# Order of the tensor engine's work in the stick-breaking attention loop, with added warm-up matmuls in the first trip

A Trainium2 kernel in raw Bass, reviewed for correctness before it was run.

## The reference

~~~python
import math, functools
import jax, jax.numpy as jnp
from jax import lax
import numpy as np
D_MODEL = 1024
BATCH = 1
SEQ = 512
DEPTH = 2
DEC_BATCH = 8
DEC_SEQ = 8
PAST_LEN = 256
PAGE_SIZE = 128
N_A = DEPTH // 2
N_B = DEPTH - N_A
D_FF = ((8 * D_MODEL // 3 + 127) // 128) * 128
P_DIM = 256
H_A = 8
DK = 128
DV = 128
QKV_DIM = H_A * (2 * DK + DV)
PROJ_A = QKV_DIM + H_A * DV + 2 * H_A
CONV_W = 4
CHUNK = 64
H_B = 16
HD_B = D_MODEL // H_B
Q_BLOCK = 128
SB_BIAS_INIT = -8.0
EPS = 1e-6
kernel_name = "yoco_gdn_stickbreaking_macaron_step"
def _rms_norm(x, g):
    xf = x.astype(jnp.float32)
    y = xf * lax.rsqrt(jnp.mean(xf * xf, axis=-1, keepdims=True) + EPS)
    return (y * g.astype(jnp.float32)).astype(x.dtype)
def _l2norm(x):
    return x * lax.rsqrt(jnp.sum(x * x, axis=-1, keepdims=True) + EPS)
def _swiglu(h, w_in, w_out):
    gu = h @ w_in
    gate, up = gu[..., :D_FF], gu[..., D_FF:]
    return (jax.nn.silu(gate) * up) @ w_out
def _gated_delta_chunked(q, k, v, g, beta, s0):
    f32 = jnp.float32
    bsz, t_len, h, dk = q.shape
    dv = v.shape[-1]
    c = min(CHUNK, t_len)
    pad = (-t_len) % c
    q = _l2norm(q.astype(f32)) * (dk ** -0.5)
    k = _l2norm(k.astype(f32))
    v = v.astype(f32)
    g = g.astype(f32)
    beta = beta.astype(f32)
    if pad:
        pw = ((0, 0), (0, pad), (0, 0), (0, 0))
        q, k, v = jnp.pad(q, pw), jnp.pad(k, pw), jnp.pad(v, pw)
        g, beta = jnp.pad(g, pw[:3]), jnp.pad(beta, pw[:3])
    n = (t_len + pad) // c
    def blk(t):
        return jnp.moveaxis(t.reshape((bsz, n, c, h) + t.shape[3:]), 3, 1)
    q, k, v, g, beta = blk(q), blk(k), blk(v), blk(g), blk(beta)
    gc = jnp.cumsum(g, axis=-1)
    incl = jnp.tril(jnp.ones((c, c), dtype=bool))
    strict = jnp.tril(jnp.ones((c, c), dtype=bool), -1)
    diff = gc[..., :, None] - gc[..., None, :]
    decay = jnp.where(incl, jnp.exp(jnp.where(incl, diff, 0.0)), 0.0)
    kb = k * beta[..., None]
    m = jnp.where(strict, jnp.einsum('bhnid,bhnjd->bhnij', kb, k) * decay, 0.0)
    eye = jnp.eye(c, dtype=f32)
    rhs = jnp.concatenate([v * beta[..., None], kb * jnp.exp(gc)[..., None]], axis=-1)
    sol = lax.linalg.triangular_solve(eye + m, rhs, left_side=True, lower=True,
                                      unit_diagonal=True)
    u, w = sol[..., :dv], sol[..., dv:]
    qk = jnp.where(incl, jnp.einsum('bhnid,bhnjd->bhnij', q, k) * decay, 0.0)
    q_dec = q * jnp.exp(gc)[..., None]
    k_dec = k * jnp.exp(gc[..., -1:] - gc)[..., None]
    g_tot = jnp.exp(gc[..., -1])
    def step(s, xs):
        u_n, w_n, qk_n, qd_n, kd_n, gt_n = xs
        v_new = u_n - jnp.einsum('bhck,bhkv->bhcv', w_n, s)
        o_n = (jnp.einsum('bhck,bhkv->bhcv', qd_n, s)
               + jnp.einsum('bhcs,bhsv->bhcv', qk_n, v_new))
        s = s * gt_n[..., None, None] + jnp.einsum('bhck,bhcv->bhkv', kd_n, v_new)
        return s, o_n
    xs = tuple(jnp.moveaxis(t, 2, 0) for t in (u, w, qk, q_dec, k_dec, g_tot))
    s_fin, o = lax.scan(step, s0.astype(f32), xs)
    o = jnp.moveaxis(jnp.moveaxis(o, 0, 2), 1, 3).reshape(bsz, n * c, h, dv)[:, :t_len]
    return o, s_fin
def _gdn_mixer(h, conv_prev, s0, w_in, w_conv, a_log, dt_bias, o_norm, w_out):
    bsz, t_len, _ = h.shape
    proj = h @ w_in
    qkv = proj[..., :QKV_DIM]
    gate = proj[..., QKV_DIM:QKV_DIM + H_A * DV]
    a_in = proj[..., QKV_DIM + H_A * DV:QKV_DIM + H_A * DV + H_A]
    b_in = proj[..., QKV_DIM + H_A * DV + H_A:]
    xp = jnp.concatenate([conv_prev.astype(qkv.dtype), qkv], axis=1)
    conv = xp[:, 0:t_len] * w_conv[0]
    for j in range(1, CONV_W):
        conv = conv + xp[:, j:j + t_len] * w_conv[j]
    conv = jax.nn.silu(conv)
    new_conv = xp[:, t_len:]
    q = conv[..., :H_A * DK].reshape(bsz, t_len, H_A, DK)
    k = conv[..., H_A * DK:2 * H_A * DK].reshape(bsz, t_len, H_A, DK)
    v = conv[..., 2 * H_A * DK:].reshape(bsz, t_len, H_A, DV)
    beta = jax.nn.sigmoid(b_in.astype(jnp.float32))
    g = -jnp.exp(a_log.astype(jnp.float32)) * jax.nn.softplus(
        a_in.astype(jnp.float32) + dt_bias.astype(jnp.float32))
    o, s_new = _gated_delta_chunked(q, k, v, g, beta, s0)
    o = _rms_norm(o.astype(h.dtype), o_norm) * jax.nn.silu(gate.reshape(bsz, t_len, H_A, DV))
    return o.reshape(bsz, t_len, H_A * DV) @ w_out, new_conv, s_new.astype(h.dtype)
def _stick_breaking(q, k, v, bias, q_start):
    f32 = jnp.float32
    t_q = q.shape[1]
    qb = min(Q_BLOCK, t_q)
    scale = HD_B ** -0.5
    bias_f = bias.astype(f32)[None, :, None, None]
    outs = []
    for s0 in range(0, t_q, qb):
        s1 = min(s0 + qb, t_q)
        n_keys = q_start + s1
        kb, vb = k[:, :n_keys], v[:, :n_keys]
        z = jnp.einsum('bqhd,bkhd->bhqk', q[:, s0:s1].astype(f32), kb.astype(f32)) * scale + bias_f
        q_pos = q_start + s0 + jnp.arange(s1 - s0)
        k_pos = jnp.arange(n_keys)
        mask = k_pos[None, :] < q_pos[:, None]
        log_keep = jnp.where(mask, jax.nn.log_sigmoid(-z), 0.0)
        after = lax.cumsum(log_keep, axis=3, reverse=True) - log_keep
        att = jnp.where(mask, jnp.exp(jax.nn.log_sigmoid(z) + after), 0.0)
        outs.append(jnp.einsum('bhqk,bkhd->bqhd', att.astype(v.dtype), vb))
    return jnp.concatenate(outs, axis=1)
def _sb_mixer(h, k_all, v_all, q_start, w_q, bias, w_o):
    bsz, t_len, _ = h.shape
    q = (h @ w_q).reshape(bsz, t_len, H_B, HD_B)
    o = _stick_breaking(q, k_all, v_all, bias, q_start)
    return o.reshape(bsz, t_len, H_B * HD_B) @ w_o
def _trunk(x, p, conv0, rec0, k_past, v_past, w):
    bsz, t_len, _ = x.shape
    q_start = 0 if k_past is None else k_past.shape[1]
    convs, recs = [], []
    k_all = v_all = k_new = v_new = None
    for i in range(DEPTH):
        x = x + 0.5 * _swiglu(_rms_norm(x, w['ffn1_norm'][i]), w['ffn1_w_in'][i], w['ffn1_w_out'][i])
        h = _rms_norm(x, w['mix_norm'][i])
        if i < N_A:
            y, c_new, s_new = _gdn_mixer(h, conv0[i], rec0[i], w['a_w_in'][i], w['a_conv'][i],
                                         w['a_A_log'][i], w['a_dt_bias'][i], w['a_o_norm'][i],
                                         w['a_w_out'][i])
            convs.append(c_new)
            recs.append(s_new)
        else:
            y = _sb_mixer(h, k_all, v_all, q_start, w['b_w_q'][i - N_A], w['b_bias'][i - N_A],
                          w['b_w_o'][i - N_A])
        x = x + y
        x = x + 0.5 * _swiglu(_rms_norm(x, w['ffn2_norm'][i]), w['ffn2_w_in'][i], w['ffn2_w_out'][i])
        x = x + (p[i] @ w['ple_w_in'][i]) * jax.nn.sigmoid(
            _rms_norm(x, w['ple_norm'][i]) @ w['ple_w_gate'][i])
        if i == N_A - 1:
            kv = _rms_norm(x, w['kv_norm']) @ w['w_kv']
            k_new = kv[..., :H_B * HD_B].reshape(bsz, t_len, H_B, HD_B)
            v_new = kv[..., H_B * HD_B:].reshape(bsz, t_len, H_B, HD_B)
            if k_past is None:
                k_all, v_all = k_new, v_new
            else:
                k_all = jnp.concatenate([k_past.astype(k_new.dtype), k_new], axis=1)
                v_all = jnp.concatenate([v_past.astype(v_new.dtype), v_new], axis=1)
    y = _rms_norm(x, w['final_norm'])
    return y, jnp.stack(convs), jnp.stack(recs), k_new, v_new
def setup_inputs(seed: int = 0) -> dict:
    key = jax.random.key(seed)
    keys = iter(jax.random.split(key, 48))
    f32 = jnp.float32
    def nrm(shape, scale=1.0):
        return jax.random.normal(next(keys), shape, f32) * scale
    def gain(shape):
        return 1.0 + 0.02 * jax.random.normal(next(keys), shape, f32)
    n_pages = PAST_LEN // PAGE_SIZE
    n_used = DEC_BATCH * n_pages
    n_phys = n_used + max(1, n_used // 4)
    page_table = jax.random.permutation(next(keys), n_phys)[:n_used].reshape(
        DEC_BATCH, n_pages).astype(jnp.int32)
    dt = jax.random.uniform(next(keys), (N_A, H_A), f32, minval=0.001, maxval=0.1)
    return {
        'x_prompt': nrm((BATCH, SEQ, D_MODEL)),
        'x_sample': nrm((DEC_BATCH, DEC_SEQ, D_MODEL)),
        'cache_k': nrm((n_phys, PAGE_SIZE, H_B, HD_B)),
        'cache_v': nrm((n_phys, PAGE_SIZE, H_B, HD_B)),
        'state_conv': nrm((N_A, DEC_BATCH, CONV_W - 1, QKV_DIM)),
        'state_rec': nrm((N_A, DEC_BATCH, H_A, DK, DV), 0.1),
        'page_table': page_table,
        'p_prompt': nrm((DEPTH, BATCH, SEQ, P_DIM)),
        'p_sample': nrm((DEPTH, DEC_BATCH, DEC_SEQ, P_DIM)),
        'ffn1_norm': gain((DEPTH, D_MODEL)),
        'ffn1_w_in': nrm((DEPTH, D_MODEL, 2 * D_FF), D_MODEL ** -0.5),
        'ffn1_w_out': nrm((DEPTH, D_FF, D_MODEL), D_FF ** -0.5),
        'mix_norm': gain((DEPTH, D_MODEL)),
        'ffn2_norm': gain((DEPTH, D_MODEL)),
        'ffn2_w_in': nrm((DEPTH, D_MODEL, 2 * D_FF), D_MODEL ** -0.5),
        'ffn2_w_out': nrm((DEPTH, D_FF, D_MODEL), D_FF ** -0.5),
        'ple_w_in': nrm((DEPTH, P_DIM, D_MODEL), P_DIM ** -0.5),
        'ple_norm': gain((DEPTH, D_MODEL)),
        'ple_w_gate': nrm((DEPTH, D_MODEL, D_MODEL), D_MODEL ** -0.5),
        'a_w_in': nrm((N_A, D_MODEL, PROJ_A), D_MODEL ** -0.5),
        'a_conv': nrm((N_A, CONV_W, QKV_DIM), CONV_W ** -0.5),
        'a_A_log': jnp.log(jax.random.uniform(next(keys), (N_A, H_A), f32, minval=1.0, maxval=16.0)),
        'a_dt_bias': dt + jnp.log(-jnp.expm1(-dt)),
        'a_o_norm': gain((N_A, DV)),
        'a_w_out': nrm((N_A, H_A * DV, D_MODEL), (H_A * DV) ** -0.5),
        'kv_norm': gain((D_MODEL,)),
        'w_kv': nrm((D_MODEL, 2 * H_B * HD_B), D_MODEL ** -0.5),
        'b_w_q': nrm((N_B, D_MODEL, H_B * HD_B), D_MODEL ** -0.5),
        'b_bias': SB_BIAS_INIT + 0.5 * jax.random.normal(next(keys), (N_B, H_B), f32),
        'b_w_o': nrm((N_B, H_B * HD_B, D_MODEL), (H_B * HD_B) ** -0.5),
        'final_norm': gain((D_MODEL,)),
    }
def reference(x_prompt, x_sample, cache_k, cache_v, state_conv, state_rec, page_table,
              p_prompt, p_sample, ffn1_norm, ffn1_w_in, ffn1_w_out, mix_norm, ffn2_norm,
              ffn2_w_in, ffn2_w_out, ple_w_in, ple_norm, ple_w_gate, a_w_in, a_conv, a_A_log,
              a_dt_bias, a_o_norm, a_w_out, kv_norm, w_kv, b_w_q, b_bias, b_w_o, final_norm):
    w = dict(ffn1_norm=ffn1_norm, ffn1_w_in=ffn1_w_in, ffn1_w_out=ffn1_w_out,
             mix_norm=mix_norm, ffn2_norm=ffn2_norm, ffn2_w_in=ffn2_w_in,
             ffn2_w_out=ffn2_w_out, ple_w_in=ple_w_in, ple_norm=ple_norm,
             ple_w_gate=ple_w_gate, a_w_in=a_w_in, a_conv=a_conv, a_A_log=a_A_log,
             a_dt_bias=a_dt_bias, a_o_norm=a_o_norm, a_w_out=a_w_out, kv_norm=kv_norm,
             w_kv=w_kv, b_w_q=b_w_q, b_bias=b_bias, b_w_o=b_w_o, final_norm=final_norm)
    bp = x_prompt.shape[0]
    conv0_p = [jnp.zeros((bp, CONV_W - 1, QKV_DIM), x_prompt.dtype) for _ in range(N_A)]
    rec0_p = [jnp.zeros((bp, H_A, DK, DV), x_prompt.dtype) for _ in range(N_A)]
    y_prompt, conv_prompt, rec_prompt, k_prompt, v_prompt = _trunk(
        x_prompt, p_prompt, conv0_p, rec0_p, None, None, w)
    db, n_pages = page_table.shape
    k_past = cache_k[page_table].reshape(db, n_pages * cache_k.shape[1], H_B, HD_B)
    v_past = cache_v[page_table].reshape(db, n_pages * cache_v.shape[1], H_B, HD_B)
    conv0_s = [state_conv[i] for i in range(N_A)]
    rec0_s = [state_rec[i] for i in range(N_A)]
    y_sample, conv_sample, rec_sample, k_sample, v_sample = _trunk(
        x_sample, p_sample, conv0_s, rec0_s, k_past, v_past, w)
    return (y_prompt, y_sample, conv_prompt, rec_prompt, k_prompt, v_prompt,
            conv_sample, rec_sample, k_sample, v_sample)
_drawn_inputs = setup_inputs
def setup_inputs(seed=0):
    import zlib
    import numpy as np
    out = dict(_drawn_inputs(seed))
    spreads = {}
    factors = {'cache_k': 6.458,
     'cache_v': 5.067,
     'ffn1_norm': 4.573,
     'ffn2_norm': 6.459,
     'ple_norm': 200.0,
     'a_o_norm': 5.499,
     'kv_norm': 7.838,
     'b_w_q': 5.923,
     'b_bias': 8.0,
     'b_w_o': 3.625,
     'final_norm': 21.015}
    for name, (base, spread) in spreads.items():
        noise = np.random.default_rng([zlib.crc32(name.encode()), seed]).standard_normal(out[name].shape)
        drawn = base * np.exp(spread * noise) if base else spread * noise
        out[name] = __import__('jax').numpy.asarray(drawn.astype(out[name].dtype))
    for name, factor in factors.items():
        out[name] = (out[name] * factor).astype(out[name].dtype)
    return out
~~~

## The kernel before

This version passed the check below.

Parts that the change does not touch are left out, as marked.

~~~python
from contextlib import ExitStack
import concourse.bass as bass
from concourse import mybir
F32 = mybir.dt.float32
F32R = mybir.dt.float32r
I32 = mybir.dt.int32
ALU = mybir.AluOpType
ACT = mybir.ActivationFunctionType
ds = bass.ds
P = 128
NEG_BIG = -1.0e30
SOFTPLUS_CAP = 40.0
EPS = 1e-6
SLOT = 2048
class Step:
    def __init__(self, kind, stats=False, after=None, sums=False, fills=(), layer=0, units=0, ka=0, kb=0, loads=None,
                 view=None, rhs=None, into=None, dst=None, scale=1.0, coef=1.0, end=False, first=0, alone=False):
        self.kind = kind
        self.stats = stats
        self.after = after
        self.sums = sums
        self.fills = fills
# ... lines 23 to 30 left out
def program(nc, A, O):
    _, TP, D = A["x_prompt"].shape
    NB, TD, _ = A["x_sample"].shape
    TS = NB * TD
    T = TP + TS
    HC = T // 2
    C0 = 320
    KD = D // P
    FF = A["ffn1_w_in"].shape[2] // 2
    FT = FF // P
    PK = A["p_prompt"].shape[-1] // P
    QKV = A["a_conv"].shape[-1]
    CT = QKV // P
    HA = A["a_A_log"].shape[-1]
    CW = A["a_conv"].shape[1]
    CP = CW - 1
    DH = P
    PROJ = A["a_w_in"].shape[-1]
    HB = A["b_bias"].shape[-1]
    HD = D // HB
    PT = TP // P
    NT = PT + 1
    NPG = A["page_table"].shape[1]
    NPHYS, PGS = A["cache_k"].shape[:2]
    assert (T, HC, KD, HA, CW, PK, NPG, HD, PGS, TS) == (576, 288, 8, 8, 4, 2, 2, 64, 128, 64) and CT == 3 * HA
    XP = CP + TP + NB * (CP + TD)
    XC = XP - CP
    GROUPS = [(0, KD), (KD, KD), (2 * KD, FT - 2 * KD)]
    AB0 = PROJ - P
    RB = 96
    NR = P - RB
    RA = NR - 2 * HA
    ctx = ExitStack()
    with ctx:
# ... lines 65 to 79 left out
        def sem(name):
            return ctx.enter_context(nc.semaphore(name))
# ... lines 82 to 187 left out
        ps = ctx.enter_context(nc.psum_tensor("ps", [P, 8, 512], F32))
        flat = ps[:].rearrange("p b n -> p (b n)")
        PARTS = ((0, C0), (C0, T))
        TILE = tuple(flat[:, 1024 * m + 512 - C0:1024 * m + 512 - C0 + T] for m in range(2))
        STAT = ps[:, 4:6, 0:HC]
        PIN = flat[:, 3 * 1024 + 512 - C0:3 * 1024 + 512 - C0 + T]
        QUARTERS = (slice(0, P // 2), slice(P // 2, P))
        TOP, BOTTOM = QUARTERS
# ... lines 196 to 282 left out
        EARLY_FILLS = 7
        SETUP_FILLS = 10
# ... lines 285 to 287 left out
        HX, HID, PR = (hx_hi, hx_lo), (hid_hi, hid_lo), (p_hi, p_lo)
# ... lines 289 to 459 left out
        def multiply_pin(pe, s, u, m):
# ... lines 461 to 471 left out
            last.then_inc(pin_done, 1)
        def keep_warm(pe, n, into):
            for _ in range(n):
                nc.tensor.matmul(ps[:, into], ident_r[:], future[:].unsqueeze(1).to_broadcast((P, 4, P)), start=True, stop=True)
# ... lines 476 to 505 left out
        LEVELS = 7
        S_LEVELS = 3
# ... lines 508 to 522 left out
        NG = HA // 2
# ... lines 524 to 561 left out
        C_G, C_B = RA, NR + RA + HA
        C_E, C_S = PT * HA, 2 * PT * HA
        squared = [gates[:, HA // 2 + j] for j in range(4)], [sqb[:, 0], sqb[:, 1], ssum[:], std[:]]
        sum_s, std16 = gates[:, HA - 2], gates[:, HA - 1]
        SQUARE_SUMS = ps[:, 6:8, 0:HC]
# ... lines 567 to 606 left out
        FIRST_SUMS, LAST_SUMS = (0, 1, 4, 5), (2, 3, 6, 7)
        SQUARED = (0, 1, 4, 5, 2, 3, 6, 7)
        o_sums = osq[5]
        O_SUMS = ps[:, 2:6:3, 0:HC]
        S_BANK = (6, 7)
        READ_BANK, ROWS_BANK, OUT_BANK = (6, 6, 6, 2), (7, 7, 7, 5), (6, 6, 6, 2)
        SW = NB * 2 * TD + (NB - 1) * 2 * TD
# ... lines 614 to 633 left out
        AB_ROWS = slice(RB, P)
# ... lines 635 to 640 left out
        def softplus_exp(act):
            R = AB_ROWS
# ... lines 643 to 700 left out
        def log_decays(dve):
            R = AB_ROWS
# ... lines 703 to 869 left out
        def gdn_pool(pool, s):
            def mask(hp, a, level):
                L = lane[a]
# ... lines 873 to 930 left out
        def gdn_act(act, s):
# ... lines 932 to 980 left out
            for hp in range(NG):
# ... lines 982 to 984 left out
                for level in range(1, LEVELS):
                    for a in range(2):
                        act.wait_ge(g["am"], cnt(hp, a, LEVELS - 1, level - 1))
                        Q = BOTTOM if level == LEVELS - 1 else slice(0, P)
# ... lines 989 to 1047 left out
        def gdn_dve(dve, s):
# ... lines 1049 to 1056 left out
            S = slice(0, TS)
# ... lines 1058 to 1163 left out
            for hp in range(NG):
# ... lines 1165 to 1175 left out
                for a in range(2):
                    L = lane[a]
# ... lines 1178 to 1189 left out
                for level in range(1, LEVELS):
                    for a in range(2):
                        L = lane[a]
                        dm, dtm = quarters_of(lane_bank(a, 2)), quarters_of(lane_bank(a, 0))
                        if level < LEVELS - 1:
                            Q = TOP if level == LEVELS - 2 else slice(0, P)
# ... lines 1196 to 1321 left out
        def gdn_pe(pe, s):
# ... lines 1323 to 1397 left out
            def sample_update(q, h):
# ... lines 1399 to 1403 left out
                for half in range(2):
                    R = slice(half * TS // 2, (half + 1) * TS // 2)
# ... lines 1406 to 1416 left out
            def spread_rows(out, p0, c, stop=True):
                R = slice(p0 // 64 * 64, p0 // 64 * 64 + 64)
# ... lines 1419 to 1456 left out
            for hp in range(NG):
# ... lines 1458 to 1488 left out
                for level in range(1, LEVELS):
                    for a in range(2):
                        L = lane[a]
# ... lines 1492 to 1546 left out
                    for a in range(2):
                        L = lane[a]
# ... lines 1549 to 1565 left out
                for a in range(2):
                    L = lane[a]
# ... lines 1568 to 1576 left out
                for i in range(PT):
                    for a in range(2):
                        L = lane[a]
# ... lines 1580 to 1588 left out
                    for a in range(2):
                        L = lane[a]
# ... lines 1591 to 1615 left out
            output_sums(LAST_SUMS, 1)
            keep_warm(pe, 3, 0)
            after(pe, "osums")
            for i in range(NT):
                n = P if i < PT else TS
                last = mm(bank(2)[0:n, HA * i:HA * i + HA], o_sums[:, i * P:i * P + n], e32[:, 0:HA], start=True, stop=True)
            done("o_by_token", last)
            keep_warm(pe, 8, 0)
            after(pe, "orec0", "orec1")
            tr(bank(5)[0:32, 0:P], rs_c[:, 0:PT * HA], ident[:])
            done("o_scale_rows", tr(bank(5)[0:HA, P:P + TS], rs_c[0:TS, PT * HA:], ident[0:TS, 0:TS]))
            keep_warm(pe, 4, 0)
            after(pe, "ilo0", "ilo1", "upd7_s")
            pe.wait_ge(g["ocp"], HA * PT)
# ... lines 1630 to 1634 left out
        NP = HB // 2
        HS = 2 * TS
        PGC = HB * TD
        ZW = 5 * 512
# ... lines 1639 to 1647 left out
        NQ = NP * NB * 2 * TD
# ... lines 1649 to 1684 left out
        O_BANK, K_BANK, PAGE_BANK = 5, 6, 7
        page_banks = [PAGE_BANK] * (NB - 1) + [4]
        BANK_A, BANK_B, BANK_C = (0, 1024), (512, 1536), 2048
        QC = TP // 2
# ... lines 1689 to 1877 left out
        def attend_dve(dve, s):
# ... lines 1879 to 1955 left out
            for n in range(NP - 1):
# ... lines 1957 to 1970 left out
                if n:
                    page_keys(n - 1)
                if n + 1 < NP:
                    far(capped, n + 1, at["zc"])
                if n:
                    k_copy(n, 3)
                else:
                    after(dve, "on")
                    for a in range(2):
                        nc.vector.tensor_copy(o_new[a * HD:(a + 1) * HD].rearrange("p f b t -> p f (b t)"), sample_tiles(a)
                                              ).then_inc(at["new_out"], 1)
                dve.wait_ge(hid_hi_done, s.n["hid"] + n + 1)
                tt(hid_lo[:, n, 0:TP], ps[:, O_BANK], hid_hi[:, n, 0:TP].bitcast(F32), ALU.subtract).then_inc(hid_done, 1)
                if n:
                    page_output(n - 1)
                if n + 1 < NP:
                    far(softplus, n + 1, at["max"])
                if n:
                    page_output_lo(n - 1)
                else:
                    k_copy(n, 1)
                    after(dve, "totn")
                    nc.vector.tensor_copy(new_r[:], ps[:, PAGE_BANK, 0:2 * NB].rearrange("p (b c) -> p b c", c=2)).then_inc(at["new_out"], 1)
                    k_copy(n, 3)
            next_step = plan[plan.index(s) + 1]
            page_capped(NP - 2)
            k_copy(NP - 1, 1)
            page_sums(NP - 2)
            k_copy(NP - 1, 3)
            page_keys(NP - 2)
            page_capped(NP - 1)
            page_sums(NP - 1)
            dve.wait_ge(hid_hi_done, s.n["hid"] + NP)
            tt(hid_lo[:, NP - 1, 0:TP], ps[:, O_BANK], hid_hi[:, NP - 1, 0:TP].bitcast(F32), ALU.subtract).then_inc(hid_done, 1)
            page_output(NP - 2)
            page_keys(NP - 1)
            page_output_lo(NP - 2)
            for m in range(2):
                split_lo(dve, (next_step, 0, 0), m)
            dve.wait_ge(at["o_lo_page"], 2 * (NP - 1))
            page_output(NP - 1)
            page_output_lo(NP - 1)
        def attend_pe(pe, s):
            mm = nc.tensor.matmul
            def tile_cols(f):
                return ps[:, 6 + f // (NP // 2), f % (NP // 2) * HS:(f % (NP // 2) + 1) * HS]
            def new_scores():
                pe.wait_ge(at["q_sample"], 2)
                for f in range(NP):
                    last = mm(tile_cols(f)[0:TS].rearrange("p (h b t) -> p h b t", h=2, t=TD), kT[:, f, TP:T], q_blocks[:, f],
                              start=True, stop=True)
                done("zn", last)
            def new_sums():
                after(pe, "keepn")
                for c in range(2):
                    last = mm(ps[0:TS, 6 + c], tril[0:TS, 0:TS], ls_new[:, c * HB // 2:(c + 1) * HB // 2].rearrange("p h x -> p (h x)"),
                              start=True, stop=True)
                done("rn", last)
            def new_outputs():
                after(pe, "attn")
                for f in range(NP):
                    last = mm(tile_cols(f), v_tok[0:TS, PT, f * P:(f + 1) * P], zb_new[:, 2 * f:2 * f + 2].rearrange("p h x -> p (h x)"),
                              start=True, stop=True)
                done("on", last)
            def k_transposes(n, g):
                if g == 0:
                    pe.wait_ge(k_page_in, 32 * (n + 1))
                pe.wait_ge(k_ev[(g + 1) % 2], 2 * n + (g + 1) // 2)
                for f in range(NP // 2):
                    c0 = (g % 2 * (NP // 2) + f) * P
                    last = nc.tensor.transpose(ps[:, K_BANK, f * P:(f + 1) * P], k_page[g // 2][:, c0:c0 + P], ident[:])
                last.then_inc(at["k_tr"], 1)
            def new_totals(which):
                pe.wait_ge(at["made"], 7)
                for n in which:
                    for c in range(2):
                        last = mm(ps[:, PAGE_BANK, 2 * n + c:2 * n + c + 1], new_cols[:, n, 4 * c:4 * c + 4].rearrange("p f x -> p (f x)"),
                                  ones[0:TS, 0:1], start=True, stop=True)
                return last
            def page_scores(n):
                for m in range(2):
                    pe.wait_ge(k_ev[m], 2 * n + 2)
                if n == NB - 1:
                    pe.wait_ge(at["att"], 5 * (NP - 1) + 1)
                elif n:
                    pe.wait_ge(at["o_sum"], n)
                else:
                    pe.wait_ge(at["new_out"], 3)
                for c in range(2):
                    for j in range(NP // 2):
                        x0 = ((4 * c + j) * NB + n) * 2 * TD
                        last = mm(ps[32 * j:32 * j + 2 * TD, page_banks[n], c * NPG * P:(c + 1) * NPG * P].rearrange("p (g n) -> p g n", n=P),
                                  q_cols[:, x0:x0 + 2 * TD], kT_page[:, :, 4 * c + j], start=True, stop=True)
                last.then_inc(at["z_page"], 1)
            def att_transposes(n):
                pe.wait_ge(at["att_page"], 2 * n + 2)
                for c in range(2):
                    for g in range(NPG):
                        x0 = (c * NPG + g) * P
                        last = nc.tensor.transpose(ps[:, page_banks[n], x0:x0 + P], att_page[n][:, c, g * P:(g + 1) * P], ident[:])
                last.then_inc(at["att_tr"], 1)
            def page_outputs(n):
                if n < NB - 1:
                    pe.wait_ge(v_page_in, 32 * (n + 1))
                else:
                    pe.wait_ge(v_last_in, 32)
                pe.wait_ge(at["att_ev"], n + 1)
                for c in range(2):
                    for g in range(NPG):
                        for j in range(NP // 2):
                            f = 4 * c + j
                            last = mm(ps[32 * j:32 * j + 2 * TD, page_banks[n], c * P:(c + 1) * P],
                                      att_keys[n][:, c, g, 32 * j:32 * j + 2 * TD], (v_page if n < NB - 1 else v_last)[g][:, f * P:(f + 1) * P],
                                      start=g == 0, stop=g == NPG - 1, skip_group_check=True)
                last.then_inc(at["o_page"], 1)
            def o_transposes(n):
                pe.wait_ge(at["o_ev"], n + 1)
                for c in range(2):
                    x0 = (2 + c) * P
                    last = nc.tensor.transpose(ps[:, page_banks[n], x0:x0 + P], o_rows[:, c], ident[:])
                last.then_inc(at["o_tr"], 1)
            def score(n, a, b, first):
                rows_ = slice(a * HD, (a + 1) * HD)
                return mm(keys(scores, a, b), kT[rows_, n, b * P:(b + 1) * P], qT[rows_, n, b * P:TP],
                          start=first, stop=False, skip_group_check=True)
            def hide(first, every):
                part = bank_of(scores, first).rearrange("p (x n) -> p x n", n=P)[:, 0:4:every]
                x = 4 // every + (every == 3)
                mm(part, ident_r[:], future[:].unsqueeze(1).to_broadcast((P, x, P)), start=False, stop=False,
                   skip_group_check=True).then_inc(at["z"], 1)
            def near_scores(n):
                if n:
                    pe.wait_ge(at["att"], 5 * n - 2)
                for b in (1, 3):
                    for a in range(2):
                        score(n, a, b, b == 1)
                score(n, 0, 2, True).then_inc(at["c_first"], 1)
                hide(BANK_B[0], 3)
                hide(BANK_B[1], 3)
                pe.wait_ge(at["c_first"], n + 1)
                score(n, 1, 2, False)
                hide(BANK_C, 2)
            def far_scores(n):
                if n:
                    pe.wait_ge(at["att"], 5 * n)
                for a in range(2):
                    score(n, a, 0, True)
                for a in range(2):
                    hide(BANK_A[a], 4)
            def sums(n, a, b):
                for b2 in range(PT - 1, b, -1):
                    for part in (ls_hi, ls_lo):
                        mm(keys(scores, a, b)[:, (b2 - b) * P:], minus_ones[:], keys(part[:, n % 2], a, b2), start=False, stop=False,
                           skip_group_check=True)
                mm(keys(scores, a, b), minus_tril[:], keys(ls_hi[:, n % 2], a, b), start=False, stop=False, skip_group_check=True)
                return mm(keys(scores, a, b), minus_tril[:], keys(ls_lo[:, n % 2], a, b), start=False, stop=True,
                          skip_group_check=True)
            def weigh(n, b):
                for a in range(2):
                    last = mm(ps[a * HD:(a + 1) * HD, O_BANK, b * P:], v_tok[:, b, n * P + a * HD:n * P + (a + 1) * HD],
                              keys(att, a, b), start=b == PT - 1, stop=b == 0, skip_group_check=True)
                return last
            for m in range(2):
                pe.wait_ge(evac[m], s.n["unit"] if m == 0 else s.n["eb"])
            near_scores(0)
            far_scores(0)
            new_scores()
            pe.wait_ge(at["made"], 5)
            keep_warm(pe, 28, O_BANK)
            for n in range(NP):
                pe.wait_ge(at["lo"], 5 * n + 3)
                sums(n, 0, 2)
                sums(n, 1, 2).then_inc(at["r"], 1)
                if n == 1:
                    k_transposes(0, 3)
                for a in range(2):
                    sums(n, a, 3)
                    sums(n, a, 1).then_inc(at["r"], 1)
                if n:
                    page_scores(n - 1)
                    k_transposes(n, 0)
                if n + 1 < NP:
                    near_scores(n + 1)
                if n:
                    k_transposes(n, 1)
                for a in range(2):
                    pe.wait_ge(at["lo"], 5 * n + 4 + a)
                    sums(n, a, 0).then_inc(at["r"], 1)
                    if n == NP - 1:
                        k_transposes(n, 2 + a)
                if n == 0:
                    new_sums()
                elif n < NP - 1:
                    k_transposes(n, 2)
                pe.wait_ge(hid_done, s.n["hid"] + n)
                pe.wait_ge(at["att"], 5 * n + 3)
                for b in (3, 2, 1):
                    weigh(n, b)
                if n == NP - 1:
                    page_scores(n)
                if n:
                    att_transposes(n - 1)
                if n + 1 < NP:
                    far_scores(n + 1)
                if n:
                    page_outputs(n - 1)
                if 0 < n < NP - 1:
                    k_transposes(n, 3)
                pe.wait_ge(at["att"], 5 * n + 5)
                weigh(n, 0).then_inc(at["o_head"], 1)
                if n:
                    o_transposes(n - 1)
                else:
                    new_outputs()
                    pe.wait_ge(at["new_out"], 2)
                    k_transposes(n, 0)
                    new_totals(range(0, NB // 2))
                    k_transposes(n, 1)
                    done("totn", new_totals(range(NB // 2, NB)))
                    k_transposes(n, 2)
            keep_warm(pe, 12, 0)
            att_transposes(NP - 1)
            keep_warm(pe, 4, 0)
            page_outputs(NP - 1)
            keep_warm(pe, 2, 0)
            o_transposes(NP - 1)
            keep_warm(pe, 8, 0)
            pe.wait_ge(at["o_lo_page"], 2 * NB)
            pe.wait_ge(hid_done, s.n["hid"] + KD)
        def x_rows_of(i):
            return P if i < PT else TS
        def act_renorm(act, s, j, m):
            if s.after is not None:
                hi, hi_done = (hid_hi, hid_hi_done) if s.into is HID else (hx_hi, hx_hi_done)
                nc.scalar.activation(hi[:, ds(j, 1)], xT[:, ds(j, 1)], ACT.Copy,
                                     scale=gain[:, ds(j + s.after, 1)]).then_inc(hi_done, 1)
            if s.sums:
                q = KD * s.n["sum"]
                if not (isinstance(j, int) and q + j < 2):
                    act.wait_ge(ssum_done, j + (q - 1))
                nc.scalar.activation(sqb[:, m:m + 1], xT[:, ds(j, 1)], ACT.Square).then_inc(sq_done, 1)
        def dve_renorm(dve, s, j):
            if s.after is not None:
                hi, lo = s.into or HX
                if s.into is HID:
                    dve.wait_ge(hid_hi_done, j + (s.n["hid"] + 1))
                else:
                    dve.wait_ge(hx_hi_done, j + (KD * s.n["hx"] + 1))
                nc.vector.scalar_tensor_tensor(lo[:, ds(j, 1)], xT[:, ds(j, 1)], gain[:, ds(j + s.after, 1)],
                                               hi[:, ds(j, 1)].bitcast(F32), ALU.mult, ALU.subtract
                                               ).then_inc(hid_done if s.into is HID else hx_done, 1)
        def pool_zero(pool, s):
            if s.n["sum"]:
                pool.wait_ge(stat_done, s.n["sum"] + 1)
                pool.wait_ge(ssum_done, KD * s.n["sum"])
            nc.gpsimd.memset(ssum[:], 0.0).then_inc(ssum_zero, 1)
            pool.wait_ge(ssum_zero, s.n["sum"] + 1)
        def pool_renorm(pool, s, j, m):
            q = KD * s.n["sum"]
            pool.wait_ge(sq_done, j + (q + 1))
            if not (isinstance(j, int) and q + j == 0):
                pool.wait_ge(ssum_done, j + q)
            nc.gpsimd.tensor_tensor(ssum[:], ssum[:], sqb[:, m], ALU.add).then_inc(ssum_done, 1)
        def move_rows(eng, s, par, which):
            for f in which:
                srcs, dst, i = s.fills[f]
                g = s.n["tok"] + f
                if g % 2 != par:
                    continue
                eng.wait_ge(tok_tr, g + 1)
                used = tok_uses(s, f, i)
                if used:
                    eng.wait_ge(tok_stored[i % 2], 16 * used)
                src = ps[0:dst.shape[0], 4 + g % 4]
                if par:
                    nc.scalar.activation(dst, src, ACT.Copy).then_inc(tok_ev[1], 1)
                else:
                    nc.vector.tensor_copy(dst, src).then_inc(tok_ev[0], 1)
        def turn_rows(pe, s, which):
            for f in which:
                srcs, dst, i = s.fills[f]
                g = s.n["tok"] + f
                if g >= 4:
                    pe.wait_ge(tok_ev[g % 2], (g - 4) // 2 + 1)
                for q, src in enumerate(srcs):
                    last = nc.tensor.transpose(ps[0:dst.shape[0], 4 + g % 4, q * P:(q + 1) * P], src, ident[:])
                last.then_inc(tok_tr, 1)
        def fills_at(s, u, m):
            if not s.fills or not isinstance(u, int):
                return ()
            i = 2 * u + m - 1 if s.kind == "lin" else u if m else -1
            return (2 * i, 2 * i + 1) if 0 <= i < NT else ()
        def turns_within(pe, s, u, m):
            fills = fills_at(s, u, m)
            return lambda k: turn_rows(pe, s, fills[k // 4:k // 4 + 1]) if k % 4 == 2 else None
        def tok_uses(s, f, i):
            return i // 2 if s.kind == "lin" else 0
        def y_size(i):
            return P if i < PT else TS
        def y_out(i):
            return O["y_prompt"][0, i * P:(i + 1) * P] if i < PT else O["y_sample"].rearrange("b t d -> (b t) d")
        def y_bank(i):
            return (4, 5, 2, 3, 0)[i]
        def left_bank(i):
            return 4 + i % 2
        HALF_D = D // 2
        def y_left(eng, i):
            n, par = y_size(i), i % 2
            eng.wait_ge(y_tr, i + 1)
            src = ps[0:n, left_bank(i)]
            if par:
                nc.scalar.activation(y_rows[0:n, i, 0:HALF_D], src, ACT.Copy).then_inc(y_left_ev[1], 1)
            else:
                nc.vector.tensor_copy(y_rows[0:n, i, 0:HALF_D], src).then_inc(y_left_ev[0], 1)
        def y_scale(eng, i):
            n, par = y_size(i), i % 2
            for at_, src in ((HALF_D, ps[0:n, y_bank(i)]), (0, y_rows[0:n, i, 0:HALF_D])):
                to, by = y_rows[0:n, i, at_:at_ + HALF_D], rs_col[0:n, i:i + 1]
                if par:
                    nc.scalar.activation(to, src, ACT.Copy, scale=by).then_inc(y_scaled[1], 1)
                else:
                    nc.vector.tensor_scalar(to, src, by, None, ALU.mult).then_inc(y_scaled[0], 1)
        def pe_left(pe, i):
            n = y_size(i)
            pe.wait_ge(y_done, KD // 2)
            if i >= 2:
                pe.wait_ge(y_left_ev[i % 2], i // 2)
            for q in range(KD // 2):
                last = nc.tensor.transpose(ps[0:n, left_bank(i), q * P:(q + 1) * P], yT[:, q, i * P:i * P + n], ident[:])
            last.then_inc(y_tr, 1)
        def pe_right(pe, i, k):
            n, q = y_size(i), k - KD // 2
            pe.wait_ge(y_done, k + 1)
            return nc.tensor.transpose(ps[0:n, y_bank(i), q * P:(q + 1) * P], yT[:, k, i * P:i * P + n], ident[:])
        def pe_end(pe, s):
            for u in range(2):
                for m in range(2):
                    multiply(pe, s, u, m)
            multiply(pe, s, 2, 0)
            for i in range(2):
                pe_left(pe, i)
            multiply(pe, s, 2, 1)
            for i in range(2, PT):
                pe_left(pe, i)
            multiply(pe, s, 3, 0)
            pe_left(pe, PT)
            multiply(pe, s, 3, 1)
            pe.wait_ge(y_left_ev[0], 3)
            pe.wait_ge(y_left_ev[1], 2)
            for m in range(2):
                pe.wait_ge(evac[m], (s.n["unit"], s.n["eb"])[m] + s.units)
            for k in range(KD // 2, KD):
                for i in range(NT):
                    last = pe_right(pe, i, k)
            last.then_inc(y_tr, 1)
            pe.wait_ge(ssum_done, KD * (s.n["sum"] + 1))
            for i in range(NT):
                n = y_size(i)
                last = nc.tensor.matmul(ps[0:n, 1, i:i + 1], ssum[:, i * P:i * P + n], ones[:, 0:1], start=True, stop=True)
            last.then_inc(stat_done, 1)
        block = ctx.enter_context(nc.Block())
        stores = [0]
        @block.sync
        def _(sp):
            def load_rest(s):
                if s.fills:
                    for u in range(2, s.units):
                        load_unit(sp, s, u // 2, u % 2)
                        if s.kind == "gu" and u > 2:
                            store_row(s, u - 3, O["v_prompt"][0].rearrange("t h d -> t (h d)"),
                                      O["v_sample"].rearrange("b t h d -> (b t) (h d)"), v_tok)
                    if s.kind == "gu":
                        load_p(1)
                elif s.units > 4:
                    with sp.Fori(1, s.units // 2) as i:
                        load_unit(sp, s, i, 0)
                        load_unit(sp, s, i, 1)
                else:
                    for u in range(2, s.units):
                        load_unit(sp, s, u // 2, u % 2)
            def store(dst, src, done=stored):
                sp.dma_start(dst, src).then_inc(done, 16)
                if done is stored:
                    stores[0] += 1
            def store_row(s, i, prompt, sample, src=None):
                g = s.n["tok"] + 2 * i
                for n in (g, g + 1):
                    sp.wait_ge(tok_ev[n % 2], n // 2 + 1)
                n = P if i < PT else TS
                dst = prompt[i * P:(i + 1) * P] if i < PT else sample
                if src is None:
                    store(dst, tok_out[0:n, i % 2], tok_stored[i % 2])
                else:
                    store(dst, src[0:n, i])
            def store_k(s, which):
                for i in which:
                    store_row(s, i, O["k_prompt"][0].rearrange("t h d -> t (h d)"), O["k_sample"].rearrange("b t h d -> (b t) (h d)"))
            def load_p(layer):
                for i in range(PT):
                    sp.dma_start(p_rows[layer][:, i], A["p_prompt"][layer, 0, i * P:(i + 1) * P]).then_inc(p_in, 16)
                sp.dma_start(p_rows[layer][0:TS, PT], A["p_sample"][layer].rearrange("b t d -> (b t) d")).then_inc(p_in, 16)
            for i in range(PT):
                sp.dma_start(x_rows[:, i], A["x_prompt"][0, i * P:(i + 1) * P]).then_inc(x_in[i], 16)
            sp.dma_start(x_rows[0:TS, PT], A["x_sample"].rearrange("b t d -> (b t) d")).then_inc(x_in[PT], 16)
            load_head(sp, products[0])
            sp.dma_start(conv_rows[:], A["a_conv"][0].rearrange("j (c p) -> (j c) p", p=P)).then_inc(old_in, 16)
            sp.dma_start(old_rows[:], A["state_conv"][0].rearrange("b j c -> (b j) c")).then_inc(old_in, 16)
            sp.dma_start(bias_b[:], A["b_bias"].partition_broadcast(P)).then_inc(small_in, 16)
            sp.dma_start(pages[:], A["page_table"].rearrange("b (o n) -> o (b n)", o=1)).then_inc(small_in, 16)
            load_p(0)
            for s in plan:
                if s.units:
                    load_rest(s)
                    if s.kind == "lin" and s.fills:
                        store_k(s, (0,))
# ... lines 2386 to 2498 left out
        def _(act):
# ... lines 2500 to 2504 left out
            for s in plan:
                def body(i, r, split):
                    N = unit_no(s, i, r)
# ... lines 2508 to 2627 left out
        def _(dve):
# ... lines 2629 to 2631 left out
            for s in plan:
                def body(i, r, split):
                    N = unit_no(s, i, r)
# ... lines 2635 to 2865 left out
_OUTS = ["y_prompt", "y_sample", "conv_prompt", "rec_prompt", "k_prompt", "v_prompt",
         "conv_sample", "rec_sample", "k_sample", "v_sample"]
def kernel(**inputs):
# ... lines 2869 to 2874 left out
    for name, value in inputs.items():
        a = _np.ascontiguousarray(value)
        arrays[f"in_{name}"] = a
        ins[name] = nc.dram_tensor(f"in_{name}", a.shape, _mybir.dt.from_np(a.dtype), kind="ExternalInput").ap()
# ... lines 2879 to 2887 left out
    outs = {n: nc.dram_tensor(f"out_{n}", tuple(shapes[n]), F32, kind="ExternalOutput").ap() for n in _OUTS}
# ... lines 2889 to 2892 left out
~~~

## The change

The change retunes the tensor engine's schedule in `attend_pe`. The next head pair's far scores are issued ahead of the page-attention transposes, so that the vector and scalar engines receive their next scores earlier. In the first trip, six warm-up matmuls fill the idle time after the sample outputs while the vector engine evacuates them, which keeps the array's clock up before the key-page transposes.

~~~diff
--- before.py
+++ after.py
@@ -2167,12 +2167,12 @@
                 for b in (3, 2, 1):
                     weigh(n, b)
                 if n == NP - 1:
                     page_scores(n)
+                if n + 1 < NP:
+                    far_scores(n + 1)
                 if n:
                     att_transposes(n - 1)
-                if n + 1 < NP:
-                    far_scores(n + 1)
                 if n:
                     page_outputs(n - 1)
                 if 0 < n < NP - 1:
                     k_transposes(n, 3)
@@ -2181,8 +2181,9 @@
                 if n:
                     o_transposes(n - 1)
                 else:
                     new_outputs()
+                    keep_warm(pe, 6, PAGE_BANK)
                     pe.wait_ge(at["new_out"], 2)
                     k_transposes(n, 0)
                     new_totals(range(0, NB // 2))
                     k_transposes(n, 1)
~~~

## The check

The check is the build for the chip, then a run in the instruction-level simulator with its race detector on. The run must end, and the outputs must be finite and agree with the reference within bounds. The ways it can end:

A. it passes
B. a data race: two accesses to the same memory (SBUF, PSUM or DRAM) that nothing orders, a PSUM bank conflict among them
C. a semaphore race: a wait that different increments can meet, or an increment or clear that is not ordered with a wait and can change what the wait sees
D. deadlock or hang: instructions wait on each other for ever, whether the build finds the cycle, the simulator stops, or the run times out
E. NaN or inf turns up in an output or on the way
F. wrong values: finite, but they differ from the reference by more than the check allows
G. a read of memory that was never written or still holds another tile's data, or an access out of bounds
H. the build refuses the kernel: no space, an operand or instruction that the hardware rules do not allow, or a check of the builder such as low-precision accumulation
I. the chip stops the program with an error

## The review, before the run

**Moved `far_scores(n + 1)`: banks.** It writes `BANK_A`, columns 0 and 1024, which are banks 0 and 2. `att_transposes(n - 1)` writes `page_banks[n - 1]`. Where both run, n is 1 to 6, so that bank is 7. The footprints are disjoint.

The guard on reuse travels with the call: `pe.wait_ge(at["att"], 5 * n)`, called with n + 1, waits for 5n + 5. That count covers all the weights of trip n. Near scores still come before far scores, so the `at["z"]` increments keep their order.

**Moved `far_scores(n + 1)`: deadlock.**
- The tensor engine now needs `att` at 5n + 5 before it issues the transposes.
- Both far `sums(n, a, 0)` of trip n are already issued by then, so `r` needs nothing later from this engine.
- The vector engine calls `page_keys(n - 1)` and then `far(capped, n + 1, at["zc"])`. It waits a little longer for the transposes and then finds its scores ready.
- A cycle would need the engine that makes the far weights of trip n to wait first on `att_tr` or `att_ev` of page n − 1, or on work that stands behind such a wait. The scalar code is not shown. However, `page_keys` on the vector engine looks like the consumer, and `att_ev` rises by one per page.
- `page_outputs(n - 1)` already stood behind the same `att` wait.

Some risk remains, but little. In trip 0 the `if n` calls are skipped, so the move changes nothing there. Trip 7 issues no far scores.

**New `keep_warm(pe, 6, PAGE_BANK)`: the least trusted place.** `keep_warm` issues `nc.tensor.matmul(ps[:, into], ..., start=True, stop=True)` with a moving operand of shape (P, 4, P). Each call therefore overwrites all 128 partitions and all 512 columns of bank 7.

What bank 7 holds at that moment:
- `new_outputs()` comes directly before it and writes `tile_cols(f)`, which is `ps[:, 6 + f // (NP // 2), ...]`.
- NP is 8 and HS is 128. Tiles f = 0..3 fill bank 6, and f = 4..7 fill all 512 columns of bank 7.
- These are the sample rows' attention outputs over the new keys, with `done("on", last)` on the last matmul.

The reader is the vector engine in its trip 0. It does `after(dve, "on")`, then two `tensor_copy` calls from `sample_tiles(a)` into `o_new`, each with `.then_inc(at["new_out"], 1)`. The destination spans all eight f, so both banks are read.

The first thing that tells the tensor engine those copies are finished is `pe.wait_ge(at["new_out"], 2)`. It used to stand directly after `new_outputs()`, ahead of the next writes to banks 6 and 7. The warm-up matmuls now sit before it.

After "on" rises, the vector engine's read of bank 7 and six tensor writes of bank 7 run with nothing between them. Program order on the tensor engine does not order them against another engine.

The copies cannot be early enough by luck either. The vector engine must first see "on", while the warm-ups are next in the tensor queue. It also stands behind `far(capped, 1, ...)`. The tiles f = 4..7 would be replaced by the `future` mask product, so the values would be wrong too.

The Trainium skill's PSUM page says a tensor write and a vector read in one bank and quadrant at once is a collision that hardware reports as an error and does not arbitrate. The race detector should stop here before outputs are compared. The write is legal in shape and the mask data are initialised, so neither a build refusal nor an unwritten read comes first.

**Other uses of warm-up.** `keep_warm(pe, 28, O_BANK)` before the loop and `keep_warm(pe, 12, 0)` after it are unchanged. Bank 6, `K_BANK`, is not touched by the new call, and `k_transposes(0, 0)` still follows the wait. `new_totals` writes bank 7 after the wait with `start=True`, so leftover warm-up data does not enter the totals.

**Semaphore counts.** The new matmuls increment nothing and the move adds no increment, so every wait total is unchanged.

Chances: A 3, B 87, C 1, D 3, E 0.5, F 4, G 0.5, H 0.5, I 0.5.

Forecast: B.

## The result

The version failed with a data race.

~~~text
PsumBankConflict: PSUM bank conflict (core 0): DVE READ(ps) and the earlier PE WRITE(ps) both use PSUM bank 7, partitions 0-31, and nothing orders them: the earlier instruction is PE instruction #15174 and engine DVE is only synchronized with PE instructions through #15168. Two engines may not access one 2048-byte PSUM bank within the same 32-partition quadrant at the same time, reads included and whether or not their bytes overlap (here partitions 0-127 on PE and 0-63 on DVE): the bank is one single-ported RAM per partition and the hardware does not arbitrate. On trn2 the NEFF runs to completion and NRT reports TRAINIUM_NC_ERROR_TYPE_PSUM_COLLISION (NRT_EXEC_COMPLETED_WITH_ERR, code 1004), a colliding read can return corrupted data and a colliding Activation or DVE write is mostly dropped; measured for every pairing of a PE write, an Activation read or write and a DVE read or write in one block, clean across quadrants and across banks. Order the two with a semaphore wait, or put them on different banks. (neuron-cc's scheduler fences such pairs, in a pass concourse does not run; Tile serializes the accesses to each PSUM bank.)
Prior Instruction I-18176 :  PE Matmult out=[dt.float32@ps_set+3584:[[4096, 128], [1, 512]]] in=[dt.float32r@future_63_set:[[128, 128], [0, 4], [1, 128]], dt.float32r@ident_r_62_set:[[128, 128], [1, 128]]] start_tensor_calc=True stop_tensor_calc=True tile_size=(128, 128) tile_position=(0, 0) 
Current Instruction I-8974 : DVE TensorCopy wait:S[at_tensor]>=3 out=[dt.float32@o_new_219_set:[[512, 64], [1, 512]]] in=[dt.float32@ps_set+3072:[[4096, 64], [128, 8], [1, 64]]]  update:S[at_new_out]++1
Prior Instruction Traceback:
  File 
~~~

## The repair

A later version passed the same check. Against the failing version:

~~~diff
--- before.py
+++ after.py
@@ -2170,25 +2170,25 @@
                     page_scores(n)
                 if n + 1 < NP:
                     far_scores(n + 1)
                 if n:
                     att_transposes(n - 1)
                 if n:
                     page_outputs(n - 1)
                 if 0 < n < NP - 1:
                     k_transposes(n, 3)
+                if n == 0:
+                    new_outputs()
                 pe.wait_ge(at["att"], 5 * n + 5)
                 weigh(n, 0).then_inc(at["o_head"], 1)
                 if n:
                     o_transposes(n - 1)
                 else:
-                    new_outputs()
-                    keep_warm(pe, 6, PAGE_BANK)
                     pe.wait_ge(at["new_out"], 2)
                     k_transposes(n, 0)
                     new_totals(range(0, NB // 2))
                     k_transposes(n, 1)
                     done("totn", new_totals(range(NB // 2, NB)))
                     k_transposes(n, 2)
             keep_warm(pe, 12, 0)
             att_transposes(NP - 1)
             keep_warm(pe, 4, 0)
~~~

## Which parts matter

Each of these was run through the same check:

- only the part of the repair at lines 2179 to 2179 (from `pe.wait_ge(at["att"], 5 * n + 5)`) of the failing version: was refused by the build ("AssertionError: on /   line 2868, in _: attend_pe(pe, s) /   line 2186, in attend_pe: new_outputs()")
- only the part of the repair at lines 2184 to 2185 (from `new_outputs()`) of the failing version: was refused by the build ("AssertionError: totn /   line 2782, in program: @block.tensor /   line 2864, in _: attend_pe(pe, s)")

## Why

**The fault.** In the `else` branch, which only trip n = 0 takes, three lines stand in a row: `new_outputs()`, `keep_warm(pe, 6, PAGE_BANK)` and `pe.wait_ge(at["new_out"], 2)`. The first fills banks 6 and 7 with the sample rows' outputs over the new keys. `tile_cols(f)` picks bank `6 + f // (NP // 2)`, so tiles 4 to 7 take all 4 × 128 columns of bank 7. The second overwrites all of bank 7 on 128 partitions. The third is the wait by which the tensor engine learns that the vector engine has copied the tiles out. It comes after the overwrite it should hold back.

**How the message arises.**
- The reader is `tensor_copy(o_new[...], sample_tiles(a))` behind `after(dve, "on")`. It prints as `wait:S[at_tensor]>=3`. The calls `done("zn", ...)`, `done("rn", ...)` and `done("on", ...)` come in that order in `attend_pe`, so 3 fits "on".
- The source `ps_set+3072:[[4096, 64], [128, 8], [1, 64]]` begins at column 3072 = 6 × 512. It takes 64 columns from each of eight tiles 128 apart, so it spans banks 6 and 7. Its 64 partitions starting at 0 make it the copy with a = 0.
- The writer's output `ps_set+3584` is 7 × 512, bank 7, with 512 columns and 128 partitions. Its operands `future` and `ident_r` are those of `keep_warm`.
- The vector engine is synchronized through tensor instruction #15168 and the write is #15174. The distance is six, the count given to `keep_warm`. That fits #15168 being the last `new_outputs` matmul and #15174 the sixth warm-up.

The write is the "earlier" access in the message. In the order the tool took them, the copy thus came after a whole-bank overwrite, and in that order tiles 4 to 7 would have been lost as well. The run stopped before any values were compared.

**The repair.** Deleting `keep_warm(pe, 6, PAGE_BANK)` removes the only unordered writer. The next writers of banks 6 and 7, `k_transposes(0, 0)` and `new_totals`, stand behind `pe.wait_ge(at["new_out"], 2)`, which the two copies raise. This is a cure: the destructive write no longer exists.

The other lines move `new_outputs()` ahead of `pe.wait_ge(at["att"], 5 * n + 5)` and `weigh(n, 0)`. The new position leaves banks 6 and 7 alone until the `new_out` wait: the only tensor work in between is `weigh(0, 0)`, which writes `O_BANK`, bank 5. That the earlier wait for "attn" inside `new_outputs()` makes no deadlock is shown by the passing run. It is not what removes the race, since the passing version before the change had `new_outputs()` directly before the wait.

The part runs say little here. Adding the early call alone issues `new_outputs()` twice, and the build stops with `AssertionError: on`. Deleting both old lines alone leaves no `new_outputs()` at all, and the build stops with `AssertionError: totn`. The two halves of the move need each other, and neither run tests the warm-up line by itself.

The smallest repair the evidence supports is to delete only the `keep_warm` line (not run). Placing it after the `new_out` wait should also order it (not run).

**What is unrelated.** Moving `far_scores(n + 1)` ahead of `att_transposes(n - 1)` has no part in it: in trip 0 there is no `att_transposes` call. The repaired version keeps that move and passes.

**Not settled.** The definitions of `after`, `done` and `sample_tiles` are left out. No run shows how far the outputs would have strayed, or whether the earlier `new_outputs()` helps the timing.

## On a chip

Very likely: the skill's PSUM page says a tensor write and a vector read of one bank and quadrant at once raise a collision error (status 1004) and that the reader mostly gets wrong data. By the code, even without an exact overlap, a copy that comes after a warm-up reads the `future` product in place of the outputs in bank 7. Neither was run on a chip.

## The review in hindsight

The forecast and the cause were right. The step that decided it was mapping `tile_cols(f)` to banks 6 and 7 with NP = 8 and HS = 128, and then asking what tells the tensor engine that the readers are done. The answer, "The warm-up matmuls now sit before it", is the whole fault, and the tool's bank 7, its a = 0 copy and its distance of six instructions agree with it.

The review also noted that values would be lost as well and that the detector would stop first; the detector did stop first, so the lost values were not seen. The suspicion of a deadlock from the moved `far_scores` was left at "Some risk remains, but little", since the scalar code is left out. The failing run does not test that, but the repaired version keeps the move and passes.

## What to carry to other kernels

A matmul added only to keep the array warm is still a write of PSUM, here of a whole bank. Find the last useful contents of that bank, its reader on another engine, and the wait that proves the reader finished; the filler must be ordered after that reader, as by that wait, or go to a bank or 32-partition quadrant where no other engine's access is pending. Check also that no accumulation group is open in the bank it goes to. When work is inserted between a producer and its release wait, check that it touches other banks, as `weigh(n, 0)` on bank 5 does in the repaired version, and that the waits guarding those banks still stand before it.
